# A change to a kernel

A Trainium2 kernel in raw Bass. Each change is traced through the code before it is run; then its result is given, and at the end why.

## The inputs

From the reference program:

~~~python
D_MODEL = 1024
BATCH = 1
SEQ = 2048
DEPTH = 2
DEC_BATCH = 8
DEC_SEQ = 4
PAST_LEN = 2048
PAGE_SIZE = 128
A_HEADS = 8
A_KV_HEADS = 2
A_GROUP = A_HEADS // A_KV_HEADS
A_HEAD_DIM = 64
WINDOW = 128
A_ROT_DIM = A_HEAD_DIM // 4
ROPE_THETA_A = 500000.0
B_HEADS = 4
B_DK = 128
B_DV = 128
RET_CHUNK = 128
ROPE_THETA_B = 10000.0
EPS = 1e-6
A_WIDTH = A_HEADS * A_HEAD_DIM
A_KV_WIDTH = A_KV_HEADS * A_HEAD_DIM
B_QK_WIDTH = B_HEADS * B_DK
B_V_WIDTH = B_HEADS * B_DV
MIX_WIDTH = A_WIDTH + B_V_WIDTH
SPLITS = (A_WIDTH, A_KV_WIDTH, A_KV_WIDTH, A_WIDTH, B_QK_WIDTH, B_QK_WIDTH, B_V_WIDTH, B_V_WIDTH)
IN_WIDTH = A_WIDTH + 2 * A_KV_WIDTH + A_WIDTH + 2 * B_QK_WIDTH + 2 * B_V_WIDTH
kernel_name = 'hymba_swa_sink_retention_step'
_drawn_inputs = setup_inputs
def setup_inputs(seed: int = 0) -> dict:
    key = jax.random.key(seed)
    ks = jax.random.split(key, 11)
    w_buf = min(WINDOW, PAST_LEN)
    f32 = jnp.float32
    return {
        'x_prompt': jax.random.normal(ks[0], (BATCH, SEQ, D_MODEL), f32),
        'x_sample': jax.random.normal(ks[1], (DEC_BATCH, DEC_SEQ, D_MODEL), f32),
        'cache_swa_k': jax.random.normal(ks[2], (DEPTH, DEC_BATCH, w_buf, A_KV_HEADS, A_HEAD_DIM), f32),
        'cache_swa_v': jax.random.normal(ks[3], (DEPTH, DEC_BATCH, w_buf, A_KV_HEADS, A_HEAD_DIM), f32),
        'state_ret': 0.5 * jax.random.normal(ks[4], (DEPTH, DEC_BATCH, B_HEADS, B_DK, B_DV), f32),
        'w_in': jax.random.normal(ks[5], (DEPTH, D_MODEL, IN_WIDTH), f32) * (D_MODEL ** -0.5),
        'w_out': jax.random.normal(ks[6], (DEPTH, MIX_WIDTH, D_MODEL), f32) * (MIX_WIDTH ** -0.5),
        'norm_g': 1.0 + 0.02 * jax.random.normal(ks[7], (DEPTH, D_MODEL), f32),
        'q_norm_g': 1.0 + 0.02 * jax.random.normal(ks[8], (DEPTH, A_HEAD_DIM), f32),
        'k_norm_g': 1.0 + 0.02 * jax.random.normal(ks[9], (DEPTH, A_HEAD_DIM), f32),
        'sinks': 0.5 * jax.random.normal(ks[10], (DEPTH, A_HEADS), f32),
    }
def setup_inputs(seed=0):
    import zlib
    import numpy as np
    out = dict(_drawn_inputs(seed))
    spreads = {}
    factors = {'q_norm_g': 8.0, 'sinks': 47.389}
    for name, (base, spread) in spreads.items():
        noise = np.random.default_rng([zlib.crc32(name.encode()), seed]).standard_normal(out[name].shape)
        drawn = base * np.exp(spread * noise) if base else spread * noise
        out[name] = jnp.asarray(drawn.astype(out[name].dtype))
    for name, factor in factors.items():
        out[name] = (out[name] * factor).astype(out[name].dtype)
    return out
~~~

## The kernel

This version passes the check below. Parts that the changes do not touch are left out, as marked.

~~~python
import concourse.bass as bass
from concourse import mybir
from contextlib import ExitStack
F32 = mybir.dt.float32
F16 = mybir.dt.float16
BF16 = mybir.dt.bfloat16
I32 = mybir.dt.int32
U16 = mybir.dt.uint16
ALU = mybir.AluOpType
ACT = mybir.ActivationFunctionType
AX = mybir.AxisListType
D_MODEL, SEQ, DEPTH, DEC_BATCH, DEC_SEQ, PAST = 1024, 2048, 2, 8, 4, 2048
# ... lines 13 to 18 left out
KT = D_MODEL // P
TILES = SEQ // P
STEPS = TILES + 1
NS = DEC_BATCH * DEC_SEQ
ROWS = SEQ + NS
A_W, KV_W, B_W = A_HEADS * A_DIM, A_KV * A_DIM, B_HEADS * DK
IN_W = 2 * A_W + 2 * KV_W + 4 * B_W
MIX_W = A_W + B_W
N_A = 2 * A_W + 2 * KV_W
N_B = 4 * 2 * DK
N_O = D_MODEL
SHIFT = 512
H_SCALE = 2.0 ** 10
TOP = 2.0 ** -14
TINY = 1e-30
NEG = -3e38
QK_TOP = 2.0 ** 11
P_TOP = 2.0 ** 14
V_DOWN = 2.0 ** -19
GAIN_MIN = 2.0 ** -40
# ... lines 39 to 44 stand in the diff
PIECES = 9 * TILES + 4
APIECE0 = {"A": 0, "B0": 3 * STEPS, "B1": 4 * STEPS}
APIECES = 5 * STEPS
MIX_OUT = (26, 25)
MIX_OUT0 = {"A": (0, 0), "B0": (9, 8), "B1": (17, 17)}
KEYS = DEC_BATCH * WINDOW
def lam(h):
    return 1.0 - 2.0 ** (-5.0 - h)
def bfloat16_bits(x):
    import numpy as np
    return (np.ascontiguousarray(x, dtype=np.float32).view(np.uint32) >> 16).astype(np.uint16)
def constants():
    import numpy as np
    f = np.float32
    c = {}
    pos = np.arange(SEQ)
    ps = PAST + np.arange(NS) % DEC_SEQ
    for name, theta, half in (("a", 500000.0, ROT // 2), ("b", 10000.0, DK // 2)):
# ... lines 63 to 98 left out
    cols[:NS, 24:32] = bs[:, None] == np.arange(DEC_BATCH)[None, :]
    c["decay"], c["decay_s"], c["cols"] = dec.astype(f), decs.astype(f), cols.astype(f)
    c["ident"] = np.eye(P, dtype=f)
    return c
class Step:
    def __init__(self, c, i=0, at=0):
        self.v, self.half, self.par = c + 2 * i, c // 2 + i, c % 2
        self.fixed = isinstance(i, int)
        self.sample = self.fixed and c == at
        self.first = self.fixed and c == (1 if at == 0 else 0)
        self.rows = NS if self.sample else P
        self.tile = self.v - 1 if not self.fixed or c > at else c
        self.col = SEQ if self.sample else self.tile * P
        self.c, self.i, self.at = c, i, at
    def __add__(self, d):
        return Step(self.c + d, self.i, self.at)
    def __sub__(self, d):
        return Step(self.c - d, self.i, self.at)
# ... lines 117 to 122 stand in the diff
    def __init__(self, eng, sem, links, times):
        self.eng, self.sem, self.links, self.base, self.n = eng, sem, links, times * links, 0
    def __call__(self, ins):
        self.n += 1
        ins.then_inc(self.sem, 1)
        self.eng.wait_ge(self.sem, self.base + self.n)
    def end(self, unwaited=0):
        assert self.n + unwaited == self.links, (self.n, self.links)
def early(c, i=0):
    s = Step(c, 2 * i)
    s.ring, s.turn = c % 4, c // 4 + i
    return s
def trunk(nc, x_prompt, x_sample, cache_k, cache_v, state_ret, w_in, w_out, norm_g, q_g, k_g, sinks,
          rope_ap, rope_as, rope_bp, rope_bs, mask_a, mask_s, decay, decay_s, cols, ident,
          y_p, y_s, nk_p, nv_p, nst_p, nk_s, nv_s, nst_s, mixed):
    with ExitStack() as ctx:
        def sb(name, shape, dt=F32):
            return ctx.enter_context(nc.sbuf_tensor(name, shape, dt))
        def sem(name):
            return ctx.enter_context(nc.semaphore(name))
        hT = sb("hT", [P, 2, KT, ROWS], F16)
        w_a = sb("w_a", [P, SHIFT + KT * N_A])
        w_b = sb("w_b", [P, SHIFT + KT * N_B])
# ... lines 146 to 154 left out
        g_all = sb("g_all", [P, DEPTH, KT])
# ... lines 156 to 161 left out
        ones = sb("ones", [P, KT])
        g_cur = sb("g_cur", [P, KT])
        w_mx, w_m1, w_am, w_q, w_s, w_gs = (sb(n, [P, m]) for n, m in (
            ("w_mx", KT), ("w_m1", 1), ("w_am", 1), ("w_q", 1), ("w_s", 1), ("w_gs", KT)))
        cs = {k: sb(f"cs_{k}", [P, 8]) for k in ("A", "B0", "B1", "O")}
# ... lines 167 to 170 left out
        xss, xms, xy, xt = (sb(n, [P, m]) for n, m in (("xss", 2), ("xms", 2), ("xy", 4), ("xt", 2)))
# ... lines 172 to 199 left out
        mT = tuple(r2[:, o:o + 1024].bitcast(F16).rearrange("p (e n) -> p e n", e=2 * KT) for o in (2336, 1312))
        mTs = r2[:, 0:256].bitcast(F16).rearrange("p (e n) -> p e n", e=2 * KT)
        mh = tuple(r2[:, o:o + 1024].bitcast(F16).rearrange("p (e n) -> p e n", e=2) for o in (3360, 288))
# ... lines 203 to 211 left out
        pe_piece, act_piece, dve_piece = sem("pe_piece"), sem("act_piece"), sem("dve_piece")
# ... lines 213 to 231 left out
        o_tm = (sem("mixedT_landed0"), sem("mixedT_landed1"))
        x_hi, x_lo = sem("x_hi"), sem("x_lo")
        h_sq, h_rs, h_xn, h_t, h_hi, h_lo = (sem(n) for n in (
            "h_squares", "h_rstd", "h_normed", "h_transposed", "h_hi", "h_lo"))
# ... lines 236 to 239 left out
        ch_ou, ch_p, ch_h = sem("chain_o_unscale"), sem("chain_prologue"), sem("chain_h")
# ... lines 241 to 243 left out
        SLOT = {"A": w_a, "B0": w_b, "B1": w_a, "O": w_b}
        WIDTH = {"A": N_A, "B0": N_B, "B1": N_B, "O": N_O}
        CH = {"A": CH_A, "B0": CH_2, "B1": CH_2, "O": CH_2}
        def hb(ph):
            return int(ph[1])
        def an(L, s):
            return L * STEPS + s.v
        def bn(ph, L, s):
            return (L * 2 + hb(ph)) * STEPS + s.v
        def hn(L, s):
            return (L + 1) * STEPS + s.v
        def tn(L, s):
            return L * TILES + s.v - 1
        def pro(L):
            return isinstance(L, int) and L < 0
        def h_banks(s):
            return XX if s.par else (TK, S0)
        def mT_of(s):
            if s.sample:
# ... lines 263 to 269 stand in the diff
            return xn if s.par else xn2
        def wn(L, kind):
            return L * 4 + BLOCKS.index(kind)
        def lpar(ph, s):
            return (s.par + 1) % 2 if ph == "B0" else s.par
        def mix_count(ph, L, s):
            p = lpar(ph, s)
            return L * MIX_OUT[p] + MIX_OUT0[ph][p] + s.half + 1
        def piece(ph, L, s, p):
            if s.sample:
                return L * PIECES + PIECE0[ph] + 2 * s.at
            n = 3 if ph == "A" else 2
            if s.fixed and s.c < s.at:
                return L * PIECES + PIECE0[ph] + s.c * n + p
            return L * PIECES + PIECE0[ph] + 1 - n + s.v * n + p
        def bank(ph, s, p):
            if s.sample:
                return PP[PIECE0[ph] % 2]
            if ph == "A":
                return PP[(s.par + p) % 2]
            return PP[(PIECE0[ph] + p + (0 if s.fixed and s.c < s.at else 1)) % 2]
        def quarter(ph, j):
            return PP[PIECE0[ph] % 2][j * NS:(j + 1) * NS, :]
# ... lines 293 to 300 left out
        def raw(kind, k, c=None):
            c0, n = (0, WIDTH[kind]) if c is None else CH[kind][c]
            return SLOT[kind][:, run(SHIFT + k * WIDTH[kind] + c0, n)]
        W_CHUNKS = {b: KT * len(CH[b]) for b in BLOCKS}
        def wparts(L, kind, k=KT, c=0):
            before = sum(W_CHUNKS[b] for b in BLOCKS[:BLOCKS.index(kind)])
            return L * sum(W_CHUNKS.values()) + before + k * len(CH[kind]) + c
        def hcols(s):
            return slice(s.col, s.col + s.rows) if s.fixed else bass.ds(s.col, P)
# ... lines 310 to 314 left out
        def load_weights(eng, kind, layer):
# ... lines 316 to 320 left out
            for k in range(KT):
# ... lines 322 to 337 left out
        def _(pe):
            def proj(ph, L, s, p, k0, k1):
# ... lines 340 to 342 left out
                if k0 == 0:
                    pe.wait_ge(dve_piece, j)
                    if ph == "O" and p == 0:
                        pe.wait_ge(o_tm[s.par], mt_count(L, s) + 16)
                    if ph == "A" and p == 0:
                        pe.wait_ge(h_lo, 16 * (L * STEPS + s.v + 1))
                for k in range(k0, k1):
                    for part, wpart in ((0, 0), (0, 1), (1, 0)):
                        if ph == "O":
                            lhs = mT_of(s)[:, part * KT + k, 0:s.rows]
                        else:
                            lhs = hT[:, part, k, hcols(s)]
                        last = nc.tensor.matmul(
                            out[0:s.rows, 0:n], lhs, w16(ph, k, p, wpart),
                            start=(k == 0 and part == 0 and wpart == 0),
                            stop=(k == KT - 1 and part == 1))
                if k1 == KT:
                    last.then_inc(pe_piece, 1)
            def proj_sample(ph, L):
                s = Step(0) if ph == "A" else mid(SAMPLE_AT)
                j0 = piece(ph, L, s, 0)
                pe.wait_ge(dve_piece, j0 + 1 if ph == "A" else j0)
                if ph == "O":
                    pe.wait_ge(o_tm[s.par], mt_count(L, s) + 16)
                if ph == "A":
                    pe.wait_ge(h_lo, 16 * (L * STEPS + SAMPLE_AT + 1))
                for k in range(KT):
                    for part, wpart in ((0, 0), (0, 1), (1, 0)):
                        lhs = mTs[:, part * KT + k, :] if ph == "O" else hT[:, part, k, SEQ:SEQ + NS]
# ... lines 372 to 375 left out
                        for j, w in enumerate(cols):
                            last = nc.tensor.matmul(
                                quarter(ph, j)[:, 0:CH_A[j][1] if ph == "A" else 256], lhs, w,
                                start=(k == 0 and part == 0 and wpart == 0),
                                stop=(k == KT - 1 and part == 1))
# ... lines 381 to 410 left out
            def a_S(L, s, g):
# ... lines 412 to 426 left out
                else:
                    for i in range(2):
                        h = 2 * g + i
                        for q, kT in ((0, kT_hi), (0, kT_lo), (1, kT_hi)):
                            for kv in range(A_KV):
                                d = slice(kv * A_DIM, (kv + 1) * A_DIM)
                                last = nc.tensor.matmul(SS[kv][:, i * 256:(i + 1) * 256],
                                                        qT16[d, q, h * P:(h + 1) * P],
                                                        kT[d, :, :].rearrange("p b t -> p (b t)"),
                                                        start=(q == 0 and kT is kT_hi), stop=(q == 1))
# ... lines 437 to 478 left out
            def b_ST(ph, L, s):
                r = s.rows
                if s.fixed and s.c == s.at + 1:
# ... lines 482 to 520 left out
            def tr8(src, banks, r):
                for k in range(KT):
# ... lines 523 to 525 left out
            def h_T(s):
                if not (s.fixed and s.c < 2):
# ... lines 528 to 530 left out
            def step2(ph, L, s, f):
                for p in range(2):
                    for half in range(2):
                        proj(ph, L, s, p, half * KT // 2, (half + 1) * KT // 2)
                        for work in f[2 * p + half]:
                            work()
            def a_step(L, s, f):
                q = KT // 4
                proj("A", L, s, 0, 0, 3 * q)
                f[0]()
                proj("A", L, s, 0, 3 * q, KT)
                proj("A", L, s, 1, 0, KT // 2)
                f[1]()
                proj("A", L, s, 1, KT // 2, KT)
# ... lines 545 to 547 left out
                proj("A", L, s, 2, 3 * q, KT)
# ... lines 549 to 580 left out
            with pe.Fori(0, (STEPS - 3) // 2) as i:
# ... lines 582 to 584 left out
            def layer(L, last):
                E, F = Step(STEPS - 1), mid(STEPS - 1)
                T0, T1, S, T2 = (mid(c) for c in range(4))
# ... lines 588 to 593 left out
                with pe.Fori(0, (STEPS - 3) // 2) as i:
# ... lines 595 to 607 left out
                for ph in ("B0", "B1"):
# ... lines 609 to 614 left out
                    step2(ph, L, T2, [
                        [lambda: b_ST(ph, L, T1)],
                        [lambda: b_OS(ph, L, T1), lambda: b_T(ph, L, S)],
                        [lambda: b_ST(ph, L, S)],
                        [lambda: b_OS(ph, L, S)]])
                    step2(ph, L, mid(4), b_work(ph, L, mid(4)))
                    with pe.Fori(0, (STEPS - 5) // 2 - hb(ph)) as i:
                        for c in (5, 6):
                            step2(ph, L, mid(c, i), b_work(ph, L, mid(c, i)))
# ... lines 624 to 630 left out
                pe.wait_ge(w_lo, wparts(L, "O"))
                step2("O", L, T0, [[lambda: b_ST("B1", L, F)], [lambda: b_OS("B1", L, F)], [], []])
                step2("O", L, T1, none)
                proj_sample("O", L)
                with pe.Fori(0, (STEPS - 3) // 2) as i:
                    for c in (3, 4):
                        step2("O", L, mid(c, i), none)
            with pe.Fori(0, DEPTH - 1) as L:
                layer(L, False)
            layer(DEPTH - 1, True)
        @block.vector
        def _(v):
            V = nc.vector
            def rsqrt(ch, x, y, t):
                ch(V.tensor_scalar(y.bitcast(I32), x.bitcast(I32), 1, None, ALU.logical_shift_right))
                V.tensor_scalar(x, x, -0.5, None, ALU.mult)
                ch(V.tensor_scalar(y.bitcast(I32), y.bitcast(I32), -1.0, MAGIC, ALU.mult, ALU.add))
                for _ in range(NEWTON):
# ... lines 649 to 656 stand in the diff
                if k == KT - 1:
                    last.then_inc(ch_wm, 1)
            def w_top(L, kind):
                n = 2 * wn(L, kind)
                v.wait_ge(ch_wm, n + 1)
                V.tensor_tensor(w_mx[:, :], w_mx[:, :], ones[:, :] if kind == "O" else g_cur[:, :],
                                ALU.mult).then_inc(ch_wm, 1)
                v.wait_ge(ch_wm, n + 2)
                V.tensor_reduce(w_m1[:, :], w_mx[:, :], AX.X, ALU.max,
                                apply_absolute_value=True).then_inc(w_max, 1)
            def w_low(L, kind, k, c):
                v.wait_ge(w_hi, wparts(L, kind, k, c) + 1)
                V.scalar_tensor_tensor(out=w16(kind, k, c, 1), in0=raw(kind, k, c), scalar=w_gs[:, run(k, 1)],
                                       in1=w16(kind, k, c, 0), op0=ALU.mult, op1=ALU.subtract).then_inc(w_lo, 1)
            def w_scale(L, kind):
                ch = Chain(v, ch_ws, 4, wn(L, kind))
                v.wait_ge(w_all, wn(L, kind) + 1)
                ch(V.tensor_scalar(w_q[:, :], w_am[:, :], TOP, TINY, ALU.mult, ALU.max))
# ... lines 675 to 693 left out
            def a_land_q(L, s):
# ... lines 695 to 700 left out
                g = qk_g[0:r, 0, :].unsqueeze(1).broadcast_to([r, A_HEADS, A_DIM])
                last = V.scalar_tensor_tensor(out=q, in0=src, scalar=cs["A"][0:r, 0:1], in1=g, op0=ALU.mult,
                                              op1=ALU.mult)
                if not s.sample:
                    last.then_inc(dve_piece, 1)
                V.tensor_reduce(ss[0:r, 0:8], sq[0:r, 0:A_W].rearrange("p (h d) -> p h d", d=A_DIM),
                                AX.X, ALU.add)
            def a_land_k(L, s):
                r, b = s.rows, s.par
                ch = Chain(v, ch_an, 4 + RSQRT_LINKS, an(L, s))
# ... lines 711 to 714 left out
                g = qk_g[0:r, 1, :].unsqueeze(1).broadcast_to([r, A_KV, A_DIM])
                last = V.scalar_tensor_tensor(out=k, in0=src, scalar=cs["A"][0:r, 0:1], in1=g, op0=ALU.mult,
                                              op1=ALU.mult)
                if not s.sample:
                    last.then_inc(dve_piece, 1)
                ch(V.tensor_reduce(ss[0:r, 8:10], sq[0:r, A_W:A_W + KV_W].rearrange("p (h d) -> p h d", d=A_DIM),
                                   AX.X, ALU.add))
                ch(V.tensor_scalar(ss[0:r, :], ss[0:r, :], 1.0 / A_DIM, EPS, ALU.mult, ALU.add))
                y = rs[0:r, b, :]
                rsqrt(ch, ss[0:r, :], y, rt[0:r, :])
                return ch
            def a_rotate(L, s, ch):
                r, b, y = s.rows, s.par, rs[0:s.rows, s.par, :]
                x = land[0:r, b, 0:A_W + KV_W].rearrange("p (h d) -> p h d", d=A_DIM)
                ch(V.tensor_tensor(x, x, y.unsqueeze(2).broadcast_to([r, A_HEADS + A_KV, A_DIM]), ALU.mult))
                tab = t_ras[0:r, :, :] if s.sample else (
                    t_rap[:, s.tile, :, :] if s.fixed else
# ... lines 732 to 735 left out
                cos = tab[:, 0, :].unsqueeze(1).broadcast_to([r, n, half])
                sin = tab[:, 1, :].unsqueeze(1).broadcast_to([r, n, half])
# ... lines 738 to 742 left out
                V.tensor_tensor(xb, rp1[0:r, :, 1, :], rp2[0:r, :, 0, :], ALU.add).then_inc(a_qk, 1)
# ... lines 744 to 750 left out
            def gate(ph, L, s, p, n, col):
                r, b = s.rows, lpar(ph, s)
                v.wait_ge(act_piece, apiece(ph, L, s, 2) + 1)
                th = land[0:r, b, col:col + n]
# ... lines 755 to 758 left out
                V.scalar_tensor_tensor(out=th, in0=th, scalar=1.0, in1=src,
                                       op0=ALU.add, op1=ALU.mult).then_inc(dve_piece, 1)
            def a_vcopy(L, s):
# ... lines 762 to 764 left out
                ch = Chain(v, ch_v, 1, tn(L, s))
# ... lines 766 to 779 left out
            def a_softmax(L, s, g):
                n = 2 * an(L, s) + g
                ch = Chain(v, ch_asm, 3, 2 * L + g) if s.sample else Chain(v, ch_asp, 2, 2 * tn(L, s) + g)
                alone(v, a_s, n + 1)
                if s.sample:
                    parts = ((S0[:, :], 0, 512), (S1[:, :], 512, 512), (TK[:, 0:NS], KEYS, NS))
                    for q, (src, o, w) in enumerate(parts):
                        last = V.tensor_tensor_reduce(
                            out=prob[:, o:o + w], in0=src, in1=t_ms[:, o:o + w].bitcast(BF16), scale=1.0,
                            scalar=-3e38,
                            op0=ALU.add, op1=ALU.max, accum_out=mr[:, g, q:q + 1])
# ... lines 791 to 794 left out
                    V.tensor_tensor(sd[:, g, 0:1], nm[:, g, 0:1], sks[:, g:g + 1], ALU.add).then_inc(a_sm, 1)
                else:
                    m = t_ma[:, 2 if s.first else s.par, :].bitcast(BF16)
                    for h in range(A_GROUP):
                        last = V.tensor_tensor_reduce(
                            out=prob[:, h * 256:(h + 1) * 256], in0=SS[h // 2][:, (h % 2) * 256:(h % 2) * 256 + 256],
                            in1=m, scale=1.0, scalar=-3e38, op0=ALU.add, op1=ALU.max,
# ... lines 802 to 806 left out
                    V.tensor_tensor(sd[:, g, :], nm[:, g, :], sk[:, gs], ALU.add).then_inc(a_sm, 1)
                ch.end()
            def a_mix(L, s, g):
                n, b = 2 * an(L, s) + g, s.par
                ch = Chain(v, ch_amx, 3, n)
                w = 1 if s.sample else A_GROUP
                v.wait_ge(a_ex, n + 1)
                ch(V.tensor_tensor(rr[:, g, 0:w], rsum[:, g, 0:w], es[:, g, 0:w], ALU.add))
# ... lines 815 to 841 left out
            def b_rope(ph, L, s):
                r, b = s.rows, lpar(ph, s)
                v.wait_ge(pe_piece, piece(ph, L, s, 0) + 1)
                tab = t_rbs[0:r, :, :] if s.sample else (
                    t_rbp[:, s.tile, :, :] if s.fixed else
                    t_rbp[:, bass.ds(s.tile, 1), :, :].rearrange("p o c d -> p (o c) d"))
                if s.sample:
                    for j in range(2):
                        src = quarter(ph, j)[:, 0:256].rearrange("p (g d) -> p g d", d=DK // 2)
                        for out, i in ((t1, 0), (t2, 1)):
                            last = V.scalar_tensor_tensor(
                                out=out[0:r, j * 256:(j + 1) * 256].rearrange("p (g d) -> p g d", d=DK // 2), in0=src,
                                scalar=cs[ph][0:r, 0:1],
                                in1=tab[:, i, :].unsqueeze(1).broadcast_to([r, 4, DK // 2]),
# ... lines 856 to 858 left out
                else:
                    src = bank(ph, s, 0)[0:r, :].rearrange("p (g d) -> p g d", d=DK // 2)
                    for out, i in ((t1, 0), (t2, 1)):
                        last = V.scalar_tensor_tensor(
                            out=out[0:r, :].rearrange("p (g d) -> p g d", d=DK // 2), in0=src,
                            scalar=cs[ph][0:r, 0:1], in1=tab[:, i, :].unsqueeze(1).broadcast_to([r, 8, DK // 2]),
                            op0=ALU.mult, op1=ALU.mult)
                    last.then_inc(dve_piece, 1)
                    v.wait_ge(dve_piece, piece(ph, L, s, 0) + 2)
# ... lines 868 to 870 left out
                V.tensor_tensor(o[:, :, 1, :], a[:, :, 1, :], c[:, :, 0, :], ALU.add).then_inc(b_qk, 1)
# ... lines 872 to 881 left out
            def b_vbd(ph, L, s):
                v.wait_ge(act_piece, apiece(ph, L, s, 1) + 1)
                b = lpar(ph, s)
                for h in range(2):
                    x = vd[0:NS, b, h * P:(h + 1) * P].unsqueeze(1).broadcast_to([NS, DEC_BATCH, P])
                    m = t_cols[0:NS, 24:32].unsqueeze(2).broadcast_to([NS, DEC_BATCH, P])
                    last = V.tensor_tensor(vbd[0:NS, h, :, :], x, m, ALU.mult)
                last.then_inc(b_vb, 1)
            def b_state(ph, L, s):
                v.wait_ge(b_o, bn(ph, L, s) + 1)
                st, h0 = state, 2 * hb(ph)
                if s.sample:
                    for h in range(2):
                        for q, bk in enumerate(((S1, X0), (X1, S0))[h]):
                            x = stS[:, h, 4 * q:4 * q + 4, :]
                            last = V.scalar_tensor_tensor(out=x, in0=x, scalar=lam(h0 + h) ** DEC_SEQ,
                                                          in1=bk[:, :].rearrange("p (b v) -> p b v", v=DV),
                                                          op0=ALU.mult, op1=ALU.add)
# ... lines 900 to 903 left out
                else:
                    for h in range(2):
                        x = st[:, h * P:(h + 1) * P]
                        last = V.scalar_tensor_tensor(out=x, in0=x, scalar=lam(h0 + h) ** P,
                                                      in1=S1[:, h * P:(h + 1) * P], op0=ALU.mult, op1=ALU.add)
                    last.then_inc(b_su, 1)
            def b_mix(ph, L, s):
                r, n, b = s.rows, bn(ph, L, s), lpar(ph, s)
                ch = Chain(v, ch_bo, 4 + RSQRT_LINKS, n)
# ... lines 913 to 915 left out
                ch(V.tensor_scalar(oms[0:r, :], oms[0:r, :], EPS, None, ALU.add))
                rsqrt(ch, oms[0:r, :], oy[0:r, :], ot[0:r, :])
# ... lines 918 to 927 left out
            def o_scale(L, s):
                r, b = s.rows, s.par
                ch = Chain(v, ch_om, 2, L * STEPS + s.v)
# ... lines 931 to 935 left out
            def o_unscale(L, s):
                r, b = s.rows, s.par
                ch = Chain(v, ch_ou, 1, L * STEPS + s.v)
# ... lines 939 to 954 left out
                    last = V.tensor_tensor(hT[:, 1, 4 * q:4 * q + 4, hcols(s)], src,
                                           hT[:, 0, 4 * q:4 * q + 4, hcols(s)], ALU.subtract)
                last.then_inc(h_lo, 16)
            def o_add(L, s, p):
                r, b = s.rows, s.par
                v.wait_ge(pe_piece, piece("O", L, s, p) + 1)
                if p == 0:
                    v.wait_ge(x_ld[b], 16 * (L * (9 - b) + s.half + 1))
                if s.sample:
                    for j in range(2 * p, 2 * p + 2):
                        x = xt_[0:r, b, j * 256:(j + 1) * 256]
                        last = V.scalar_tensor_tensor(out=x, in0=quarter("O", j)[:, 0:256], scalar=mdd[0:r, b:b + 1],
                                                      in1=x, op0=ALU.mult, op1=ALU.add)
                    if p == 1:
                        last.then_inc(dve_piece, 1)
                    return
                x = xt_[0:r, b, p * 512:(p + 1) * 512]
                V.scalar_tensor_tensor(out=x, in0=bank("O", s, p)[0:r, :], scalar=mdd[0:r, b:b + 1], in1=x,
# ... lines 973 to 983 stand in the diff
                r, cols = (NS, slice(0, 1)) if j == 0 else (P, slice(0, 2))
                ch = Chain(v, ch_p, 1 + RSQRT_LINKS, j)
                v.wait_ge(h_sq, 2 * j + 1)
                ch(V.tensor_scalar(xms[0:r, cols], xss[0:r, cols], 1.0 / D_MODEL, EPS, ALU.mult, ALU.add))
                y = xy[0:r, 2 * (j % 2) + cols.start:2 * (j % 2) + cols.stop]
                rsqrt(ch, xms[0:r, cols], y, xt[0:r, cols])
                V.tensor_scalar(y, y, H_SCALE, None, ALU.mult).then_inc(h_rs, 1 if j == 0 else 2)
                ch.end()
            E = Step(STEPS - 1)
            v.sem_inc(dve_piece, 1)
            V.memset(ones[:, :], 1.0)
            V.memset(r2[:, :], 0.0).then_inc(init, 1)
            v.wait_ge(init, 1)
            v.wait_ge(id_ld, ID_LOADS * 16)
            V.memset(kT_hi[:, :, :], 0.0)
            V.memset(kT_lo[:, :, :], 0.0)
            w_gain(0).then_inc(ch_l, 1)
            v.wait_ge(ch_l, 1)
# ... lines 1002 to 1004 left out
            for j in range(1, PAIRS + 1):
# ... lines 1006 to 1016 left out
                if j > 3:
                    for q in PRO_K[j - 4]:
                        for c in range(3):
                            w_low(0, "A", q, c)
            h_lo_part(E)
            v.wait_ge(c_ld, CONST_LOADS * 16)
            def layer(L, last):
# ... lines 1024 to 1032 left out
                ch = Chain(v, ch_g, 6, L)
# ... lines 1034 to 1041 left out
                def a_step(s, k=None):
                    if not (s.fixed and s.c < 2):
                        a_lo(L, s - 1)
                    a_land_q(L, s)
                    if not (s.fixed and s.c < 2):
# ... lines 1047 to 1049 left out
                    if not (s.fixed and s.c < 2):
# ... lines 1051 to 1053 left out
                    if k is not None:
                        w_low(L, "B0", k, 0)
# ... lines 1056 to 1064 left out
                    if k is not None:
                        w_low(L, "B0", k, 1)
                for c in range(CV0):
# ... lines 1068 to 1075 left out
                with v.Fori(0, KT // 2) as i:
                    for c in (0, 1):
                        a_step(Step(CV0 + c, i), c + 2 * i)
                for c in range(CV0 + KT, STEPS):
                    a_step(Step(c))
                T0, T1, S, T2 = (mid(c) for c in range(4))
                F = mid(STEPS - 1)
# ... lines 1083 to 1100 left out
                def b_step(ph, s, k=None):
# ... lines 1102 to 1104 left out
                    if k is not None:
                        w_low(L, nxt, k, 0)
# ... lines 1107 to 1109 left out
                    if k is not None:
                        w_low(L, nxt, k, 1)
                for ph, nxt in (("B0", "B1"), ("B1", "O")):
# ... lines 1113 to 1119 left out
                    b_rope(ph, L, S)
                    gate(ph, L, S, 1, 256, 768)
                    b_decay(ph, L, T1)
                    b_vbd(ph, L, S)
                    b_state(ph, L, T1)
                    b_mix(ph, L, T1)
                    b_decay(ph, L, S)
# ... lines 1127 to 1130 left out
                    b_state(ph, L, S)
                    b_mix(ph, L, S)
                    for c in range(4, CV0):
                        b_step(ph, mid(c))
# ... lines 1135 to 1141 left out
                    with v.Fori(0, KT // 2) as i:
                        for c in (0, 1):
                            b_step(ph, mid(CV0 + c, i), c + 2 * i)
# ... lines 1145 to 1155 left out
                gate("B1", L, F, 1, 256, 768)
                o_scale(L, S)
                b_decay("B1", L, F)
                o_mlo(L, T1)
                b_state("B1", L, F)
                b_mix("B1", L, F)
                o_add(L, T0, 0)
                o_mlo(L, S)
                def o_step(s, k=None):
                    far = not (s.fixed and s.c >= STEPS - 2)
                    if not (s - 1).sample:
                        o_add(L, s - 1, 1)
                    if not (s.fixed and s.c == 1):
                        old = T0 if s.sample else T1 if s.fixed and s.c == SAMPLE_AT + 1 else s - 2
                        v.wait_ge(dve_piece, piece("O", L, old, 1) + 2)
                        o_unscale(L, s)
                    if far:
                        o_scale(L, s + 2)
# ... lines 1174 to 1208 stand in the diff
                    h_rstd(L, F)
                    x_low(L, F)
            with v.Fori(0, DEPTH - 1) as L:
                layer(L, False)
            layer(DEPTH - 1, True)
        @block.scalar
        def _(act):
            A = nc.scalar
            def w_high(L, kind, k, c):
                act.wait_ge(w_sc, wn(L, kind) + 1)
                done = wparts(L, kind, k, c)
                if not isinstance(done, int) or done > 0:
                    act.wait_ge(w_lo, done)
                A.activation(w16(kind, k, c, 0), raw(kind, k, c), ACT.Copy,
                             scale=w_gs[:, run(k, 1)]).then_inc(w_hi, 1)
            def a_q(L, s):
                r = s.rows
                act.wait_ge(pe_piece, piece("A", L, s, 0) + 1)
# ... lines 1227 to 1230 left out
            def a_kv(L, s):
# ... lines 1232 to 1235 left out
                if s.fixed and s.c == 2:
# ... lines 1237 to 1292 left out
            def b_vg(ph, L, s):
                r, b, c = s.rows, lpar(ph, s), cs[ph]
                act.wait_ge(pe_piece, piece(ph, L, s, 1) + 1)
                if ph == "B0" and s.fixed and s.c == 1:
# ... lines 1297 to 1313 left out
            def b_tout(ph, L, s):
                act.wait_ge(b_tk, bn(ph, L, s) + 1)
                if s.sample:
                    A.activation(qkT[:, 0:4 * NS], TK[:, 0:4 * NS], ACT.Copy)
                    for h in range(2):
                        last = A.activation(
                            qtm[:, h, :].rearrange("p (b x) -> p b x", x=NS + DEC_SEQ)[:, :, 0:DEC_SEQ],
                            TK[:, h * NS:(h + 1) * NS].rearrange("p (b x) -> p b x", x=DEC_SEQ), ACT.Copy)
                else:
                    last = A.activation(qkT[:, :], TK[:, :], ACT.Copy)
                last.then_inc(b_te, 1)
            def b_squares(ph, L, s):
                r = s.rows
                act.wait_ge(b_o, bn(ph, L, s) + 1)
                for h in range(2):
                    last = A.activation(osq[0:r, h * P:(h + 1) * P], OB[0:r, h * P:(h + 1) * P], ACT.Square,
                                        accum_out=oss[0:r, h:h + 1])
                last.then_inc(b_sq, 1)
# ... lines 1332 to 1339 stand in the diff
            def h_squares(L, s):
                r = s.rows
                if pro(L):
                    act.wait_ge(x4_ld[s.ring], 16 * (s.turn + 1))
                    x, out, col = x4[0:r, s.ring, :], xsq, 0 if s.par or s.sample else 1
                    if not s.sample:
                        act.wait_ge(h_sq, s.v)
                else:
                    act.wait_ge(dve_piece, piece("O", L, s, 1) + 2)
                    x, out, col = xt_[0:r, s.par, :], xjunk, 0
                A.activation(out[0:r, :], x, ACT.Square, accum_out=xss[0:r, col:col + 1]).then_inc(h_sq, 1)
            def h_norm(s):
                r, x, col = s.rows, x4[0:s.rows, s.ring, :], 0 if s.sample else (2, 3, 0, 1)[(s.c - 1) % 4]
                if not (s.fixed and s.c < 2):
                    act.wait_ge(h_t, s.v - 1)
                act.wait_ge(h_rs, s.v + 1)
                A.activation(xn_of(s)[0:r, :], x, ACT.Copy, scale=xy[0:r, col:col + 1]).then_inc(h_xn, 1)
            def h_hi_part(s):
# ... lines 1358 to 1385 left out
            def layer(L, last):
                def a_step(s, k=None):
                    tail, old = not s.sample, not (s.fixed and s.c < 2)
# ... lines 1389 to 1398 left out
                    if k is not None:
# ... lines 1400 to 1407 left out
                    if k is not None:
# ... lines 1409 to 1412 left out
                for c in range(CV0):
                    a_step(Step(c))
                with act.Fori(0, KT // 2) as i:
                    for c in (0, 1):
                        a_step(Step(CV0 + c, i), c + 2 * i)
                for c in range(CV0 + KT, STEPS):
# ... lines 1419 to 1423 left out
                T0, T1, S, T2 = (mid(c) for c in range(4))
                F = mid(STEPS - 1)
# ... lines 1426 to 1431 left out
                def b_step(ph, s, k=None):
                    nxt = "B1" if ph == "B0" else "O"
                    b_tout(ph, L, s - 1)
                    if k is not None:
# ... lines 1436 to 1438 left out
                    if k is not None:
                        w_high(L, nxt, k, 1)
                for ph in ("B0", "B1"):
# ... lines 1442 to 1447 left out
                    b_vg(ph, L, S)
                    b_tout(ph, L, T1)
                    b_squares(ph, L, T1)
                    b_tout(ph, L, S)
                    act.wait_ge(b_mx, bn(ph, L, T1) + 1)
                    b_vg(ph, L, T2)
                    b_squares(ph, L, S)
                    for c in range(4, CV0):
                        b_step(ph, mid(c))
                    with act.Fori(0, KT // 2) as i:
                        for c in (0, 1):
                            b_step(ph, mid(CV0 + c, i), c + 2 * i)
                    b_step(ph, F - 1)
                    if ph == "B0":
                        b_step(ph, F)
                o_mhi(L, T0)
                b_tout("B1", L, F - 1)
                b_squares("B1", L, F - 1)
                b_vg("B1", L, F)
# ... lines 1467 to 1475 stand in the diff
                    if not (s.fixed and s.c >= STEPS - 2):
                        o_mhi(L, s + 2)
                    if k is not None:
                        w_high(L + 1, "A", k, 0)
                    if not last:
                        x_high(L, s - 1)
# ... lines 1482 to 1493 stand in the diff
                    x_high(L, F)
            with act.Fori(0, DEPTH - 1) as L:
                layer(L, False)
            layer(DEPTH - 1, True)
        @block.gpsimd
        def _(pool):
            G = nc.gpsimd
            def share_max(L, kind):
                alone(pool, w_max, wn(L, kind) + 1)
                G.partition_all_reduce(w_am[:, :], w_m1[:, :], P, bass.bass_isa.ReduceOp.max).then_inc(w_all, 1)
            load_weights(G, "A", 0)
            for p in range(2):
                pool.sem_inc(mix_out[p], 16)
            pool.sem_inc(st_out, 64)
            share_max(0, "A")
# ... lines 1509 to 1515 stand in the diff
                layer(L, False)
            layer(DEPTH - 1, True)
        @block.sync
        def _(sp):
            def xs(s, prompt, sample):
                return sample if s.sample else (
                    prompt[s.col:s.col + P, :] if s.fixed else prompt[bass.ds(s.col, P), :])
            def load_x(L, s, prompt, sample):
                sp.dma_start(xt_[0:s.rows, s.par, :], xs(s, prompt, sample)).then_inc(x_ld[s.par], 16)
            def mixed_rows(s):
                return slice(s.col, s.col + s.rows) if s.fixed else bass.ds(s.col, P)
            def store_mix(ph, L, s):
                p = lpar(ph, s)
                if ph == "A":
                    sp.wait_ge(a_mx, 2 * an(L, s) + 2)
                    c0, n = 0, A_W
                else:
                    sp.wait_ge(b_mx, bn(ph, L, s) + 1)
                    c0, n = A_W + hb(ph) * 256, 256
                sp.dma_start(mixed[mixed_rows(s), c0:c0 + n], mix[0:s.rows, p, 0:n]).then_inc(mix_out[p], 16)
            def load_mixed(L, s):
                p = s.par
                if s.fixed and s.c <= SAMPLE_AT:
                    for c in (1, 2):
                        sp.wait_ge(mix_out[c % 2], 16 * mix_count("B1", L, mid(c)) + 16)
# ... lines 1541 to 1552 left out
            def load_gains(layer):
                one = slice(layer, layer + 1) if isinstance(layer, int) else bass.ds(layer, 1)
                for c, src in enumerate((q_g, k_g)):
                    sp.dma_start(qk_g[:, c, :], src[one, :].broadcast_to([P, A_DIM])).then_inc(qk_ld, 16)
# ... lines 1557 to 1570 left out
            for l in range(DEPTH):
                loads.append((sk_all[:, l, :], sinks[l:l + 1, :].broadcast_to([P, A_HEADS])))
                for h in range(A_HEADS):
                    g, q = h // A_GROUP, h % A_GROUP
                    loads.append((sks_all[q * NS:(q + 1) * NS, l, g:g + 1],
                                  sinks[l:l + 1, h:h + 1].broadcast_to([NS, 1])))
# ... lines 1577 to 1596 left out
            def layer(L, last):
# ... lines 1598 to 1608 left out
                with sp.Fori(0, (STEPS - 3) // 2) as i:
# ... lines 1610 to 1616 left out
                T0, T1, S, T2 = (mid(c) for c in range(4))
                F = mid(STEPS - 1)
                def mixed_T(s):
                    if s.fixed and s.c == 1:
                        alone(sp, b_o, bn("B1", L, F) + 1)
                    elif not s.sample and not (s.fixed and s.c == 0):
                        old = T0 if s.fixed and s.c == SAMPLE_AT + 1 else T1 if s.fixed and s.c == SAMPLE_AT + 2 else s - 2
                        alone(sp, pe_piece, piece("O", L, old, 1) + 1)
                    alone(sp, o_lo, L * STEPS + s.v + 1)
                    sp.dma_start_transpose(mT_of(s), mh_of(s)[0:s.rows, :, :].rearrange("p e n -> p (e n)")
                                           ).then_inc(o_tm[s.par], 16)
# ... lines 1628 to 1631 left out
                for ph in ("B0", "B1"):
                    store_mix(ph, L, T0)
                    store_mix(ph, L, T1)
                    for h in range(2):
                        sp.wait_ge(b_su, bn(ph, L, S) + 1)
                        dst = at(nst_s)[:, :, 2 * hb(ph) + h, :, :].rearrange("o b k v -> k (o b) v")
                        sp.dma_start(dst, stS[:, h, :, :]).then_inc(sts_out, 16)
                    store_mix(ph, L, S)
# ... lines 1640 to 1647 left out
                    with sp.Fori(0, (STEPS - 5) // 2) as i:
                        for c in (3, 4):
                            store_mix(ph, L, mid(c, i))
                    if ph == "B1":
                        mixed_T(T0)
                        load_mixed(L, S)
# ... lines 1654 to 1664 left out
                def store_y(s):
                    sp.wait_ge(dve_piece, piece("O", L, s, 1) + 2)
# ... lines 1667 to 1669 left out
                def o_step(s):
                    if not s.sample and not (s.fixed and s.c == STEPS - 1):
                        mixed_T(s + 1)
                    if not (s.fixed and s.c >= STEPS - 3):
                        sp.wait_ge(o_lo, L * STEPS + (s + 1).v + 1)
                        load_mixed(L, s + 3)
                    if s.fixed and s.c == STEPS - 2 and not last:
                        load_caches(L + 1)
                    p = s - 1
                    store_y(p)
                    if not (s.fixed and s.c == STEPS - 1):
                        alone(sp, y_out[p.par], 16 * (L * (9 - p.par) + p.half + 1))
                        load_x(L, s + 1, ys, ysm)
                    if s.fixed and s.c == 1:
                        mixed_T(T2)
                for c in range(1, 4):
                    o_step(mid(c))
                with sp.Fori(0, (STEPS - 9) // 2) as i:
                    for c in (4, 5):
                        o_step(mid(c, i))
                for c in range(STEPS - 5, STEPS):
                    o_step(mid(c))
# ... lines 1692 to 1694 left out
            with sp.Fori(0, DEPTH - 1) as L:
# ... lines 1696 to 1714 left out
def kernel(**inputs):
# ... lines 1716 to 1722 left out
    for name in _INS + _CONSTS:
        a = _np.ascontiguousarray(inputs[name] if name in _INS else tables[name])
        arrays[f"in_{name}"] = a
        args.append(nc.dram_tensor(f"in_{name}", a.shape, _mybir.dt.from_np(a.dtype), kind="ExternalInput").ap())
    for i, shape in enumerate(_OUTS):
        args.append(nc.dram_tensor(f"out_{i}", shape, _mybir.dt.float32, kind="ExternalOutput").ap())
# ... lines 1729 to 1732 left out
~~~

## The check

Each version is built for the chip and then run in the instruction-level simulator with its race detector on. The run must end, and the outputs must be finite and agree with the reference within bounds. A version can fail by a data race, a semaphore race, a deadlock, NaN or inf, wrong values, a read of memory that it has not written, or a refusal by the build. The simulator fills memory that was never written with NaN and refuses most reads of bytes that still belong to an earlier tile. The race detector takes semaphore waits and drains, with what follows from them, as order. Queue order serves between TensorE's matmuls and transposes, except in the row-tile case below; on another engine it does not order a compute instruction's write after an earlier compute instruction's read, whatever the distance. It also counts as data races, when nothing orders them, two engines on one PSUM bank and 32-partition quadrant, reads included; two matmuls from different row tiles of one tiling mode into one bank and quadrant; and two Pool instructions in which different Q7 cores both read or both write the same 16 partitions, the cores being counted from each operand's start partition. A wait on an engine's compute instruction covers its earlier compute instructions. Most reads of SBUF or PSUM bytes last written under another tensor's name are refused, padding included.

## Change 1, to the kernel above

~~~diff
--- before.py
+++ after.py
@@ -39,6 +39,7 @@
 MAGIC = 1597463007.0
 NEWTON = 3
 RSQRT_LINKS = 2 + 3 * NEWTON
+RSQRT1_LINKS = 2 + 2 * NEWTON
 CH_A = ((0, A_W), (A_W, 2 * KV_W), (A_W + 2 * KV_W, A_W))
 CH_2 = ((0, 512), (512, 512))
 PIECE0 = {"A": 0, "B0": 3 * TILES + 1, "B1": 5 * TILES + 2, "O": 7 * TILES + 3}
@@ -117,6 +118,7 @@
 SAMPLE_AT = 2
 PRO_K = ((0, 1), (2, 3), (4, 5), (6,), (7,))
 CV0 = 7
+CVO = 8
 def mid(c, i=0):
     return Step(c, i, SAMPLE_AT)
 class Chain:
@@ -263,7 +265,7 @@
                 return mTs
             return mT[s.par if s.fixed and s.c < SAMPLE_AT else 1 - s.par]
         def mh_of(s):
-            return mh[0 if s.fixed and s.c < SAMPLE_AT else 1 - s.par]
+            return mh[0 if s.fixed and s.c < SAMPLE_AT else s.par]
         def mt_count(L, s):
             return 16 * (L * (9 - s.par) + s.half)
         def xn_of(s):
@@ -649,8 +651,13 @@
                     ch(V.tensor_tensor(t, y, y, ALU.mult))
                     ch(V.tensor_tensor(t, t, x, ALU.mult))
                     ch(V.scalar_tensor_tensor(out=y, in0=t, scalar=1.5, in1=y, op0=ALU.add, op1=ALU.mult))
-            def bc(col, n):
-                return col.broadcast_to([col.shape[0], n])
+            def rsqrt1(ch, x, y, t):
+                ch(V.tensor_scalar(y.bitcast(I32), x.bitcast(I32), 1, None, ALU.logical_shift_right))
+                V.tensor_scalar(x, x, -0.5, None, ALU.mult)
+                ch(V.tensor_scalar(y.bitcast(I32), y.bitcast(I32), -1.0, MAGIC, ALU.mult, ALU.add))
+                for _ in range(NEWTON):
+                    ch(V.tensor_scalar(t, y, y, x, ALU.mult, ALU.mult))
+                    ch(V.tensor_scalar(y, t, 1.5, y, ALU.add, ALU.mult))
             def w_absmax(L, kind, k):
                 v.wait_ge(w_ld[k // 4], 64 * (wn(L, kind) + 3 + 2 * L))
                 last = V.tensor_reduce(w_mx[:, k:k + 1], raw(kind, k), AX.X, ALU.max, apply_absolute_value=True)
@@ -973,11 +980,11 @@
                                        op0=ALU.mult, op1=ALU.add).then_inc(dve_piece, 1)
             def h_rstd(L, s):
                 r, b = s.rows, s.par
-                ch = Chain(v, ch_h, 1 + RSQRT_LINKS, L * STEPS + s.v)
+                ch = Chain(v, ch_h, 1 + RSQRT1_LINKS, L * STEPS + s.v)
                 v.wait_ge(h_sq, hn(L, s) + 1)
                 ch(V.tensor_scalar(xms[0:r, 0:1], xss[0:r, 0:1], 1.0 / D_MODEL, EPS, ALU.mult, ALU.add))
                 y = xy[0:r, b:b + 1]
-                rsqrt(ch, xms[0:r, 0:1], y, xt[0:r, 0:1])
+                rsqrt1(ch, xms[0:r, 0:1], y, xt[0:r, 0:1])
                 V.tensor_scalar(y, y, H_SCALE, None, ALU.mult).then_inc(h_rs, 1)
                 ch.end()
             def h_rstd_pair(j):
@@ -1174,35 +1181,35 @@
                     if s.sample:
                         o_add(L, s, 0)
                         o_add(L, s, 1)
+                    if not last:
+                        h_rstd(L, s - 1)
                     if k is not None:
                         w_low(L + 1, "A", k, 0)
-                    if not last:
-                        h_rstd(L, s - 1)
                     if far:
                         o_mlo(L, s + 2)
                     if not last:
                         x_low(L, s - 1)
+                    if k is not None:
+                        w_low(L + 1, "A", k, 1)
                     if not s.sample:
                         o_add(L, s, 0)
                     if k is not None:
-                        w_low(L + 1, "A", k, 1)
                         w_low(L + 1, "A", k, 2)
                 if not last:
                     w_gain(L + 1).then_inc(ch_l, 1)
                     v.wait_ge(ch_l, L * 2 + 3)
-                for c in range(1, CV0):
+                for c in range(1, CVO):
                     o_step(mid(c))
-                    if not last and 3 <= c < 6:
-                        for q in ((0, 1), (2, 3, 4), (5, 6, 7))[c - 3]:
+                    if not last and 4 <= c < 7:
+                        for q in ((0, 1), (2, 3, 4), (5, 6, 7))[c - 4]:
                             w_absmax(L + 1, "A", q)
-                    if not last and c == 5:
+                    if not last and c == 6:
                         w_top(L + 1, "A")
-                    if not last and c == 6:
+                    if not last and c == 7:
                         w_scale(L + 1, "A")
                 with v.Fori(0, KT // 2) as i:
                     for c in (0, 1):
-                        o_step(mid(CV0 + c, i), None if last else c + 2 * i)
-                o_step(F - 1)
+                        o_step(mid(CVO + c, i), None if last else c + 2 * i)
                 o_step(F)
                 o_add(L, F, 1)
                 if not last:
@@ -1332,8 +1339,8 @@
             def o_mhi(L, s):
                 r, b = s.rows, s.par
                 act.wait_ge(o_sc, L * STEPS + s.v + 1)
-                if s.fixed and s.c == 1:
-                    act.wait_ge(o_tm[0], mt_count(L, s - 1) + 16)
+                if s.fixed and s.c in (1, SAMPLE_AT):
+                    act.wait_ge(o_tm[1 - b], mt_count(L, s - 1) + 16)
                 elif not (s.fixed and s.c == 0):
                     act.wait_ge(o_tm[b], mt_count(L, s))
                 A.activation(mh_of(s)[0:r, 0, :], mxt[0:r, b, :], ACT.Copy, scale=minv[0:r, b:b + 1]).then_inc(o_hi, 1)
@@ -1467,9 +1474,9 @@
                 o_mhi(L, T1)
                 b_tout("B1", L, F)
                 b_squares("B1", L, F)
+                o_mhi(L, S)
                 act.wait_ge(st_out, (L + 1) * 64 + 64)
                 act.wait_ge(b_sq, bn("B1", L, F) + 1)
-                o_mhi(L, S)
                 def o_step(s, k=None):
                     if not last:
                         h_squares(L, s - 1)
@@ -1482,12 +1489,11 @@
                     if k is not None:
                         w_high(L + 1, "A", k, 1)
                         w_high(L + 1, "A", k, 2)
-                for c in range(1, CV0):
+                for c in range(1, CVO):
                     o_step(mid(c))
                 with act.Fori(0, KT // 2) as i:
                     for c in (0, 1):
-                        o_step(mid(CV0 + c, i), None if last else c + 2 * i)
-                o_step(F - 1)
+                        o_step(mid(CVO + c, i), None if last else c + 2 * i)
                 o_step(F)
                 if not last:
                     h_squares(L, F)
@@ -1509,7 +1515,7 @@
             def layer(L, last):
                 for kind, after in (("B0", "A"), ("B1", "B0"), ("O", "B1"), ("A", "O"))[:3 if last else 4]:
                     nl = L + 1 if kind == "A" else L
-                    pool.wait_ge(dve_piece, L * PIECES + PIECE0[after] + 1)
+                    pool.wait_ge(dve_piece, L * PIECES + PIECE0[after] + (3 if kind == 'A' else 1))
                     load_weights(G, kind, nl)
                     share_max(nl, kind)
             with pool.Fori(0, DEPTH - 1) as L:
~~~

### Trace

1. Hunks in order.
 - `RSQRT1_LINKS = 2 + 2 * NEWTON` = 8, and `CVO = 8`.
 - `mh_of` selects `s.par` for c >= 2, so the scratch in `r2` swaps.
 - `bc` leaves; `rsqrt1` arrives and is used by `h_rstd` on `xms`, `xy`, `xt`, semaphore `ch_h`.
 - Vector `o_step`: `h_rstd` goes before `w_low(k,0)`, and `w_low(k,1)` goes before `o_add(s,0)`.
 - Vector O phase: unrolled c is 1..7, the weight statistics move one step later, the `Fori` starts at 8, and `o_step(F - 1)` is removed.
 - Scalar: `o_mhi` waits differently for S, `o_mhi(L, S)` moves before two waits, and the same loop shift is made.
 - Pool: the wait for the next layer's A weights goes from +1 to +3.

2. `rsqrt1` links: one for the shift, one for the magic step, two per round for three rounds, making 8. `h_rstd` adds one before it, and `Chain(v, ch_h, 1 + RSQRT1_LINKS, ...)` claims 9. `ch.end()` holds. The operands `y` and `x` in `V.tensor_scalar(t, y, y, x, ...)` are `[r,1]` fp32 pointer scalars of one dtype, which the Trainium skill's vector-engine page requires of two such scalars. The unchained `V.tensor_scalar(x, x, -0.5, ...)` is covered by the wait on the next link. The arithmetic is y·(1.5 − 0.5·x·y²), as in `rsqrt`.

3. `bc`: no printed line calls it. Its absence leaves nothing undefined in what is visible.

4. `mh_of` now gives T0, T1, S, c=3, c=4 the buffers 0, 0, 0, 1, 0. Does S overwrite T1's data? `o_mhi` for S has b=0 and waits `o_tm[1]` at `mt_count(L, S-1) + 16` = 16·8L+16, which is T1's finished transpose. For c=4 the wait is `o_tm[0]` at 16·(9L+2), covering T0 and S. For c=3 it is `o_tm[1]` at 16·(8L+1), and `mh[1]` is otherwise first used there. Reuse within the O phase is ordered.

5. Does the new wait for S close a cycle? T1's transpose needs `o_lo` of T1 and `b_o` of F. Vector issues `o_mlo(L, T1)` before `b_state` of F. Scalar issues `b_tout("B1", L, F)` and `b_squares` before `o_mhi(L, S)`. SP's issue of T1's transpose is in left-out lines; nothing printed needs S first.

6. `o_mhi(L, S)` now precedes the `st_out` and `b_sq` waits. It writes `mh[0]` at columns 3360 on, and the first writer of `mh[1]` (c=3) still follows both waits. Whether `mTs`, columns 0 to 255, shared the old protection depends on the left-out `r2` layout, so this remains undecided.

7. `w_low(k,1)` before `o_add(s,0)`: it needs `w_high(k,1)`, which Scalar issues after `x_high(s-1)`. That `w_high` waits `w_lo` of (k,0), already issued by Vector. Neither printed wait needs `o_add(s,0)`, so no cycle shows.

8. Pool's +3: `dve_piece` starts at 1, and the two pieces of O's T0 bring it to `PIECE0["O"] + 3`. `o_add(L, s - 1, 1)` at c=1 supplies the last of them, and `w_absmax` begins only at c=4. The wait is satisfiable.

9. Loop bounds. TILES=16, STEPS=17, F is c=16, KT=8. The unrolled part runs c=1..7. `o_step(mid(CVO + c, i))` with i=0..3 has v = 8+2i and 9+2i: trip 0 does 8 and 9, trip 2 does 12 and 13, trip 3 does 14 and 15. Then F does 16. Every step runs once, and k = 0..7 is complete.

10. Do the guards inside `o_step` survive c=15 entering the loop? `far = not (s.fixed and s.c >= STEPS - 2)` must be false at 15. `self.fixed = isinstance(i, int)`, and in the `Fori` i is a loop register, so `fixed` is False and `far` is True on every trip. Besides, `s.c` there is 9, not 15. The old loop ran 7..14, whose farthest lookahead was 16; the removed `o_step(F - 1)` was the fixed-step call that suppressed the lookahead at 15.

11. In trip 3 at v=15, Vector therefore runs `o_scale(L, s + 2)` and `o_mlo(L, s + 2)` with v=17. Scalar's guard `if not (s.fixed and s.c >= STEPS - 2): o_mhi(L, s + 2)` likewise runs for v=17. There is no step 17 in a layer.

12. Does SP supply a row block for it? `o_step` on SP loads `load_mixed(L, s + 3)` only while not (fixed and c >= STEPS - 3 = 14). Its dynamic loop runs (17-9)//2 = 4 trips, v = 4..11, loading 7..14; then fixed c=12 and 13 load 15 and 16. Nothing loads 17. Odd steps 1..15 give eight loads of parity 1 per layer, while step 17 has half 8 and would be a ninth.

13. The load wait in `o_scale` lies in left-out lines, but `o_scale` consumes the `mxt` that `load_mixed` fills by DMA, so it must be gated on that load. In layer 0 the ninth odd load would be layer 1's T1, issued only after layer 1's own A and B work, which the blocked Vector queue must perform. In the last layer no such load exists. Vector stops at v=15 in layer 0 before `o_add(L, s, 0)`.

14. The stall spreads: `dve_piece` stops growing, so PE's `pe.wait_ge(dve_piece, j)` for the remaining O pieces and SP's `store_y` wait are never met. Scalar's `o_mhi` for 17 waits `o_sc` at 17L+18, which the blocked `o_scale` would have raised. If the left-out wait were somehow met, the extra increments of `o_sc`, `ch_om` and `o_lo` would collide with layer 1's step 0 counts, which share v = 17(L+1).

15. Weighing: the step-6 alias is only possible. The lookahead to a nonexistent step 17 occurs on every schedule, in the first layer. The forecast is a hang at the final loop trip of the O phase, with Vector waiting for a mixed-row load that cannot be issued.

Verdict before the run: it deadlocks (chance of passing: 4 in 100).

### Result

The version deadlocked.

~~~text
DeadlockException: Deadlock detected!
simulate(): machine quiescent with 6 timeline(s) still parked — deadlock:
  Core 0: DVE waits for SP, SP waits for DVE.
  The program has branches, so an instruction said to be still to come may never run.
  Core 0: DVE is stuck at I-10467 (TensorReduce, kernel.py:939): mixed_loaded1 (Sem154) is 128 and must be >= 144. SP I-16706 (DMACopy, kernel.py:1550) adds 16 on each pass of its loop, and SP is stuck in that loop at I-17006; 9 more instructions would add to it.
  Core 0: SP is stuck at I-17006 (EventSemaphore, just before kernel.py:1636): x_lo (Sem165) is 14 and must be >= 15. DVE I-10002 (TensorScalarPtr, kernel.py:956) adds 1 on each pass of its loop, and DVE is stuck in that loop at I-10467; 10 more instructions would add to it.
  Core 0: ACT is stuck at I-15299 (EventSemaphore, just before kernel.py:1346): o_scale (Sem159) is 17 and must be >= 18. DVE I-9854 (Reciprocal, kernel.py:941) adds 1 on each pass of its loop, and DVE is stuck in that loop at I-10467; 23 more instructions would add to it.
  Core 0: PL is stuck at I-16452 (DMACopy, kernel.py:335): dve_piece (Sem110) is 145 and must be >= 149. DVE I-6942 (TensorScalarPtr, kernel.py:766) adds 1 on each pass of its loop, and DVE is stuck in that loop at I-10467; 187 more instructions would add to it.
  Core 0: PE is stuck at I-17584 (FusedRegOps, just before kernel.py:357): dve_piece (Sem110) is 145 and must be >= 146. DVE I-6942 (TensorScalarPtr, kernel.py:766) adds 1 on each pass of its loop, and DVE is stuck in that loop at I-10467; 187 more instructions would add to it.
~~~

## Trying a fix

Steps 10 to 13 found this fault. `mixed_loaded1` at 128 is the eight odd loads, and 144 is the missing ninth. Scalar's `o_scale` wait for 18 is step 17 in layer 0. A repair must make step 15 fixed on Vector and Scalar while keeping all eight weight chunks.

~~~diff
--- before.py
+++ after.py
@@ -1208,7 +1208,9 @@
                     if not last and c == 7:
                         w_scale(L + 1, "A")
-                with v.Fori(0, KT // 2) as i:
+                with v.Fori(0, KT // 2 - 1) as i:
                     for c in (0, 1):
                         o_step(mid(CVO + c, i), None if last else c + 2 * i)
+                o_step(F - 2, None if last else KT - 2)
+                o_step(F - 1, None if last else KT - 1)
                 o_step(F)
                 o_add(L, F, 1)
@@ -1492,7 +1494,9 @@
                 for c in range(1, CVO):
                     o_step(mid(c))
-                with act.Fori(0, KT // 2) as i:
+                with act.Fori(0, KT // 2 - 1) as i:
                     for c in (0, 1):
                         o_step(mid(CVO + c, i), None if last else c + 2 * i)
+                o_step(F - 2, None if last else KT - 2)
+                o_step(F - 1, None if last else KT - 1)
                 o_step(F)
                 if not last:
~~~

Three trips run steps 8 to 13 with k 0 to 5; fixed steps 14 and 15 take k 6 and 7. Step 14 still looks ahead to 16, and 15 looks no further, so no ninth odd load is needed and all counts close at the layer's end. The first run stopped in layer 0, so a later race could still show, most likely the scratch reuse of step 6. The same orders in steps 1 to 14 already ran, so passing is likely. Chance of passing: 83 in 100.

The patched version passed the check.

The run confirms that with step 15 fixed no wait for a ninth odd load remains, in either layer; step 14 is unrolled only because the loop takes two steps a trip. It also bears out the forecast: no race showed at the reuse of step 6. The patch cures the fault and adds no wait. It gives up the full loop: `o_step(F - 1)` returns, now with weight work, and step 14 is unrolled too. SP already ends in fixed steps and needs no mending. The patched version was not run on a chip.

## Why change 1 failed

The rule comes from the code: `self.fixed = isinstance(i, int)`, so a step made with a loop register can never satisfy the guard `s.fixed and s.c >= STEPS - 2`. Before the change the loop ended at 14, and the peeled call after it made 15 a fixed step. By the code a chip would hang too, since the next load that could raise `mixed_loaded1` needs Vector work that stands behind the blocked wait; not run.

The trace in hindsight. The forecast of a hang was right, and steps 10 to 13 found the real cause. Step 13 rested on left-out lines for the load wait in `o_scale`; the message bears it out.

Step 14 misses where SP stalls. At SP's step 15 `store_y` handles v = 14 and needs 143 + 2 = 145 of `dve_piece`, which had been reached; SP is parked on `x_lo`, which Vector would raise in `x_low` after the blocked `o_scale`.

The open doubt of step 6, `mTs` against the earlier `o_mhi(L, S)`, is settled for the check: the patched version keeps that move and passes. So is step 5's ordering question.

To carry over. When a change moves a peeled iteration into a runtime loop, evaluate every guard that tests for a fixed step on the loop's last trip, and compare any lookahead with what the producing queue really issues.
